# Low-rank gate product of the decay step moved to split float32r operands

A Trainium2 kernel in raw Bass, reviewed for correctness before it was run.

## The reference

~~~python
import math
import jax, jax.numpy as jnp
from jax import lax
import numpy as np
D_MODEL = 1024
BATCH = 1
SEQ = 512
DEPTH = 1
DEC_BATCH = 8
DEC_SEQ = 8
PAST_LEN = 4096
PAGE_SIZE = 128
GLA_HEADS = 4
GLA_DK = (D_MODEL // 2) // GLA_HEADS
GLA_DV = D_MODEL // GLA_HEADS
GLA_GATE_RANK = 16
GLA_TAU = 16.0
HGRN_EXPAND = 128
HGRN_HEADS = D_MODEL // HGRN_EXPAND
HGRN_DV = D_MODEL // HGRN_HEADS
LB_FLOOR = 1e-20
D_FF = ((8 * D_MODEL // 3 + 255) // 256) * 256
CHUNK = 64
EPS = 1e-6
SPLIT_SIZES = (
    GLA_HEADS * GLA_DK,
    GLA_HEADS * GLA_DK,
    GLA_HEADS * GLA_DV,
    GLA_HEADS * GLA_DV,
    GLA_GATE_RANK,
    HGRN_HEADS * HGRN_EXPAND,
    HGRN_HEADS * HGRN_EXPAND,
    HGRN_HEADS * HGRN_DV,
    HGRN_HEADS * HGRN_DV,
    D_MODEL,
    D_MODEL,
)
D_IN = sum(SPLIT_SIZES)
kernel_name = "gla_hgrn2_parallel_decoder_step"
def rms_norm(x, w):
    xf = x.astype(jnp.float32)
    y = xf * lax.rsqrt(jnp.mean(xf * xf, axis=-1, keepdims=True) + EPS)
    return (y * w.astype(jnp.float32)).astype(x.dtype)
def chunked_gated_linear(q, k, v, log_a, s0):
    B, L, H, dk = q.shape
    dv = v.shape[-1]
    c = math.gcd(L, CHUNK)
    n = L // c
    def to_chunks(t):
        return t.astype(jnp.float32).reshape(B, n, c, H, t.shape[-1]).transpose(1, 0, 3, 2, 4)
    causal = jnp.tril(jnp.ones((c, c), dtype=bool))[None, None, :, :, None]
    def step(S, inp):
        qc, kc, vc, gc = inp
        b = jnp.cumsum(gc, axis=2)
        o_inter = jnp.einsum('bhtk,bhkv->bhtv', qc * jnp.exp(b), S)
        diff = b[:, :, :, None, :] - b[:, :, None, :, :]
        decay = jnp.where(causal, jnp.exp(jnp.where(causal, diff, 0.0)), 0.0)
        scores = jnp.einsum('bhtk,bhsk,bhtsk->bhts', qc, kc, decay)
        o = o_inter + jnp.einsum('bhts,bhsv->bhtv', scores, vc)
        b_last = b[:, :, -1:, :]
        S_new = jnp.exp(b_last[:, :, 0, :])[..., None] * S + jnp.einsum(
            'bhsk,bhsv->bhkv', kc * jnp.exp(b_last - b), vc)
        return S_new, o
    S_fin, o = lax.scan(step, s0.astype(jnp.float32),
                        (to_chunks(q), to_chunks(k), to_chunks(v), to_chunks(log_a)))
    o = o.transpose(1, 0, 3, 2, 4).reshape(B, L, H, dv)
    return o, S_fin
def head_norm_gate(o, w, gate):
    y = o * lax.rsqrt(jnp.mean(o * o, axis=-1, keepdims=True) + EPS) * w.astype(jnp.float32)
    B, L, H, d = o.shape
    g = jax.nn.silu(gate.astype(jnp.float32)).reshape(B, L, H, d)
    return (y * g).reshape(B, L, H * d)
def token_mix(h, w_in_l, w_lr2_l, b_lr_l, gla_onorm_l, log_lb_l, log1m_lb_l,
              hgrn_onorm_l, w_out_l, s_gla, s_hg):
    B, L, _ = h.shape
    split_points = [int(p) for p in np.cumsum(SPLIT_SIZES)[:-1]]
    proj = h @ w_in_l
    (gq, gk, gv, gg, glr, hq, hf, hi, hg, ga, gb) = jnp.split(proj, split_points, axis=-1)
    q = gq.reshape(B, L, GLA_HEADS, GLA_DK) * (GLA_DK ** -0.5)
    k = gk.reshape(B, L, GLA_HEADS, GLA_DK)
    v = gv.reshape(B, L, GLA_HEADS, GLA_DV)
    log_a = jax.nn.log_sigmoid((glr @ w_lr2_l + b_lr_l).astype(jnp.float32)) / GLA_TAU
    log_a = log_a.reshape(B, L, GLA_HEADS, GLA_DK)
    o_gla, s_gla_new = chunked_gated_linear(q, k, v, log_a, s_gla)
    o_gla = head_norm_gate(o_gla, gla_onorm_l, gg)
    z = hf.astype(jnp.float32)
    log_f = jnp.logaddexp(log_lb_l, log1m_lb_l + jax.nn.log_sigmoid(z))
    key = jnp.exp(log1m_lb_l + jax.nn.log_sigmoid(-z))
    q2 = hq.reshape(B, L, HGRN_HEADS, HGRN_EXPAND)
    k2 = key.reshape(B, L, HGRN_HEADS, HGRN_EXPAND)
    lf = log_f.reshape(B, L, HGRN_HEADS, HGRN_EXPAND)
    v2 = hi.reshape(B, L, HGRN_HEADS, HGRN_DV)
    o_hg, s_hg_new = chunked_gated_linear(q2, k2, v2, lf, s_hg)
    o_hg = head_norm_gate(o_hg, hgrn_onorm_l, hg)
    merged = (jax.nn.sigmoid(ga.astype(jnp.float32)) * o_gla
              + jax.nn.sigmoid(gb.astype(jnp.float32)) * o_hg).astype(h.dtype)
    return merged @ w_out_l, s_gla_new, s_hg_new
def swiglu(h, w_ffn_in_l, w_ffn_out_l):
    a, u = jnp.split(h @ w_ffn_in_l, 2, axis=-1)
    return (jax.nn.silu(a) * u) @ w_ffn_out_l
def setup_inputs(seed: int = 0) -> dict:
    key = jax.random.key(seed)
    ks = jax.random.split(key, 16)
    f32 = jnp.float32
    nrm = lambda k, s, sc: jax.random.normal(k, s, f32) * sc
    gain = lambda k, s: 1.0 + 0.05 * jax.random.normal(k, s, f32)
    return {
        "x_prompt": nrm(ks[0], (BATCH, SEQ, D_MODEL), 1.0),
        "x_sample": nrm(ks[1], (DEC_BATCH, DEC_SEQ, D_MODEL), 1.0),
        "state_gla": nrm(ks[2], (DEPTH, DEC_BATCH, GLA_HEADS, GLA_DK, GLA_DV), 0.5),
        "state_hgrn": nrm(ks[3], (DEPTH, DEC_BATCH, HGRN_HEADS, HGRN_EXPAND, HGRN_DV), 0.5),
        "norm_mix_pre": gain(ks[4], (DEPTH, D_MODEL)),
        "norm_mix_post": gain(ks[5], (DEPTH, D_MODEL)),
        "norm_ffn_pre": gain(ks[6], (DEPTH, D_MODEL)),
        "norm_ffn_post": gain(ks[7], (DEPTH, D_MODEL)),
        "w_in": nrm(ks[8], (DEPTH, D_MODEL, D_IN), D_MODEL ** -0.5),
        "gla_w_lr2": nrm(ks[9], (DEPTH, GLA_GATE_RANK, GLA_HEADS * GLA_DK), GLA_GATE_RANK ** -0.5),
        "gla_b_lr": nrm(ks[10], (DEPTH, GLA_HEADS * GLA_DK), 0.1),
        "gla_onorm": gain(ks[11], (DEPTH, GLA_DV)),
        "hgrn_lb": nrm(ks[12], (DEPTH, HGRN_HEADS * HGRN_EXPAND), 0.5),
        "hgrn_onorm": gain(ks[13], (DEPTH, HGRN_DV)),
        "w_out": nrm(ks[14], (DEPTH, D_MODEL, D_MODEL), D_MODEL ** -0.5),
        "w_ffn_in": nrm(jax.random.fold_in(ks[15], 0), (DEPTH, D_MODEL, 2 * D_FF), D_MODEL ** -0.5),
        "w_ffn_out": nrm(jax.random.fold_in(ks[15], 1), (DEPTH, D_FF, D_MODEL), D_FF ** -0.5),
    }
def reference(x_prompt, x_sample, state_gla, state_hgrn, norm_mix_pre, norm_mix_post,
              norm_ffn_pre, norm_ffn_post, w_in, gla_w_lr2, gla_b_lr, gla_onorm,
              hgrn_lb, hgrn_onorm, w_out, w_ffn_in, w_ffn_out):
    sm = jax.nn.softmax(hgrn_lb.astype(jnp.float32), axis=0)
    lb = jnp.cumsum(sm, axis=0) - sm[0:1]
    lb = jnp.clip(lb, 0.0, 1.0 - 1e-6)
    log_lb = jnp.log(jnp.maximum(lb, LB_FLOOR))
    log1m_lb = jnp.log1p(-lb)
    B = x_prompt.shape[0]
    zero_gla = jnp.zeros((B, GLA_HEADS, GLA_DK, GLA_DV), jnp.float32)
    zero_hg = jnp.zeros((B, HGRN_HEADS, HGRN_EXPAND, HGRN_DV), jnp.float32)
    xp, xs = x_prompt, x_sample
    gla_p, gla_s, hg_p, hg_s = [], [], [], []
    for l in range(DEPTH):
        def layer(x, s_gla, s_hg):
            m, s_gla_new, s_hg_new = token_mix(
                rms_norm(x, norm_mix_pre[l]), w_in[l], gla_w_lr2[l], gla_b_lr[l],
                gla_onorm[l], log_lb[l], log1m_lb[l], hgrn_onorm[l], w_out[l], s_gla, s_hg)
            h = x + rms_norm(m, norm_mix_post[l])
            f = swiglu(rms_norm(h, norm_ffn_pre[l]), w_ffn_in[l], w_ffn_out[l])
            return h + rms_norm(f, norm_ffn_post[l]), s_gla_new, s_hg_new
        xp, sgp, shp = layer(xp, zero_gla, zero_hg)
        xs, sgs, shs = layer(xs, state_gla[l], state_hgrn[l])
        gla_p.append(sgp); gla_s.append(sgs); hg_p.append(shp); hg_s.append(shs)
    return (xp, xs, jnp.stack(gla_p), jnp.stack(gla_s), jnp.stack(hg_p), jnp.stack(hg_s))
_drawn_inputs = setup_inputs
def setup_inputs(seed=0):
    import zlib
    import numpy as np
    out = dict(_drawn_inputs(seed))
    spreads = {}
    factors = {}
    for name, (base, spread) in spreads.items():
        noise = np.random.default_rng([zlib.crc32(name.encode()), seed]).standard_normal(out[name].shape)
        drawn = base * np.exp(spread * noise) if base else spread * noise
        out[name] = __import__('jax').numpy.asarray(drawn.astype(out[name].dtype))
    for name, factor in factors.items():
        out[name] = (out[name] * factor).astype(out[name].dtype)
    return out
~~~

## The kernel before

This version passed the check below.

Parts that the change does not touch are left out, as marked.

~~~python
from contextlib import ExitStack
import concourse.bass as bass
import concourse.mybir as mybir
ALU = mybir.AluOpType
ACT = mybir.ActivationFunctionType
F32 = mybir.dt.float32
F32R = mybir.dt.float32r
I32 = mybir.dt.int32
P = 128
D = 1024
KT = D // P
TP, NB, SL = 512, 8, 8
TS = NB * SL
T = TP + TS
HT = T // 2
C = 128
NC = TP // C
NT = NC + 1
GH, HH = 4, 8
GR, DVG = 16, 256
FF = 2816
FT = FF // P
EPS = 1e-6
TAU = 16.0
LEVELS = (1, 2, 4, 8, 16, 32, 64)
STRIP = 32
NL = len(LEVELS)
TURNS = [(a, b) for a in range(4) for b in range(4)]
DVE_TURNS = 2
G = GH
ENDS = [0]
for _w in (512, 512, 1024, 1024, GR, 1024, 1024, 1024, 1024, 1024, 1024):
    ENDS.append(ENDS[-1] + _w)
GQ, GK, GV, GG, GLR, HQ, HF, HI, HG, GA, GB = ENDS[:-1]
UNITS = [(HF, 256, 0), (HF, 256, 1), (GK, 128, 0), (GQ, 128, 0), (HQ, 256, 0), (HQ, 256, 1),
# ... lines 36 to 38 left out
NU = len(UNITS)
V0, GATE0 = 6, 10
V_ORDER = (0, 1, 4, 2, 3)
V_BANK = {0: 2, 1: 3, 4: 4, 2: 0, 3: 1}
X_BANK = (0, 4, 2, 0, 6)
X_PARTS = ((0, 0, P), (1, 0, P), (2, 0, HT - 2 * P), (2, HT - 2 * P, P), (3, 0, P), (4, 0, TS))
NX = len(X_PARTS)
FIRST_X = 3
UB = 1 + G * NU
UC = UB + D // P
HALF = D // 2
KPAIRS = FT // 2
ND = 2 * KPAIRS
ORDER = (NC, 0, 1, 2, 3)
OUT_BANK = ((0, 1, 2, 3, 4), (5, 6, 7, 0, 1))
TURN_BANK = (2, 4, 6, 2, 4)
SET = ((6, 7, 2, 3), (0, 1, 4, 5))
F_BANK = {(0, 4): 6, (0, 0): 7, (0, 1): 2, (0, 2): 3, (0, 3): 0, (1, 4): 1, (1, 0): 4, (1, 1): 5, (1, 2): 6, (1, 3): 7}
PRODUCTS = {"p1": ("a11", "u0"), "p2": ("a12", "d0"), "p3": ("a11", "u1"), "p4": ("a12", "d1"),
# ... lines 58 to 60 left out
TURN = ("m1", "m6", "m7", "m5", "m2", "m4", "m3")
PLAIN = 2
PAIR_ORDER = ([(0, "p1"), (0, "p3"), (0, "p2"), (0, "p4"), (1, "p3"), (1, "p4"), (1, "p1"), (1, "p2")]
              + [(0, m) for m in ("p5", "p6", "p7", "p8")] + [(1, m) for m in ("p5", "p7", "p6", "p8")]
              + [(i, m) for i in range(PLAIN, FT) for m in TURN])
PRODUCT_NO = {im: r for r, im in enumerate(PAIR_ORDER)}
BANK = {"p1": 0, "p2": 0, "p3": 1, "p4": 1, "p5": 2, "p6": 2, "p7": 3, "p8": 3, "m1": 0, "m2": 0, "m5": 1, "m3": 1, "m6": 2, "m7": 3, "m4": 3}
STARTS = ("p1", "p3", "p5", "p7", "m1", "m5", "m6", "m7")
FIRST = {(0, "w0"): 1, (0, "w1"): 2, (1, "w1"): 3, (1, "w0"): 4}
GROUPS = ("g0", "g3", "g2", "g1")
GROUP_OF = {"u0": ("w0", 0), "d0": ("w0", 1), "u1": ("w1", 0), "d1": ("w1", 1), "b11": ("g0", 0), "b21": ("g0", 1), "t2": ("g3", 0), "t4": ("g3", 1), "b22": ("g1", 0), "t1": ("g2", 0), "t3": ("g2", 1)}
X_ORDER = ("a11", "a12", "a21", "a22", "s2", "s1", "s3", "s4")
X_PLACE = {"a21": 6, "a11": 0, "a12": 1, "a22": 2, "s1": 3, "s2": 4, "s3": 5, "s4": 6}
# ... lines 74 to 84 left out
GSLOT, GOWNER, SPARE = group_slots()
D_SLOTS = (SPARE, GSLOT[FT - 1, "g2"], GSLOT[FT - 1, "g0"], GSLOT[FT - 1, "g3"])
NRAW, NSPL = 2, 3
NOW = {2: ["decay"], 6: ["level0"], 8: ["level1"], 9: ["level2"],
       10: ["level3"], 11: ["level4"], 12: ["level5"], 13: ["level6"], 15: ["ds0", "ds1"],
       16: ["o0", "o1"], 17: ["o2", "o3"]}
LATE = {0: ["ss0", "ss1"], 1: ["ss2", "ss3"], 3: ["norm1", "norm2"], 4: ["norm0"]}
LAST = {0: ["ss0", "ss1"], 1: ["ss2", "ss3"], 2: ["norm1", "norm2", "norm0"]}
NTAIL = 3
# ... lines 94 to 96 left out
SLOTS = [(j, n) for j in range(G + 1) for n in range(NU if j < G else NTAIL)]
NO, PLACE, USES = {}, {}, [0, 0]
# ... lines 99 to 110 left out
def build(nc, x_prompt, x_sample, state_gla, state_hgrn, norm_mix_pre, norm_mix_post, norm_ffn_pre,
# ... lines 112 to 114 left out
    def sb(name, shape, dt=F32, on=None):
        return (on or keep).enter_context(nc.sbuf_tensor(name, shape, dt))
    def sem(name):
        return keep.enter_context(nc.semaphore(name))
# ... lines 119 to 131 left out
    ps = keep.enter_context(nc.psum_tensor("ps", [P, 8, 512], F32))
    def proj(u):
        return ps[:, 2 * (u % 2):2 * (u % 2) + 2, 0:HT]
    def out_bank(half, c):
        return ps[:, OUT_BANK[half][c], :]
    def slot(j, name):
        first = 4 + 2 * PLACE[j, name][0]
        return ps[:, first:first + 2, :].rearrange("p a b -> p (a b)")
    def halves(ap):
        return ap.rearrange("p (a b) -> p a b", a=2)
    w_raw = [sem(f"w_raw{i}") for i in range(NRAW)]
    w_hi = sem("w_hi")
    w_lo = sem("w_lo")
    low_s = sem("low_s")
    unit_done = sem("unit_done")
    unit_free = sem("unit_free")
    step_done = sem("step_done")
    step_free = [sem("step_free0"), sem("step_free1")]
    small = sem("small")
    consts = sem("consts")
    setup = sem("setup")
    x_in = [sem(f"x_in{c}") for c in range(NT)]
    gain_in = sem("gain_in")
    sum_1 = sem("sum_1")
    gain_row = sem("gain_row")
    squared = sem("squared")
    scaled = sem("scaled")
# ... lines 159 to 218 left out
    def split_hi(u, nk=KT):
        nc.scalar.activation(w_hi_t[:, u % NSPL, 0:nk, :], w_raw_t[:, u % NRAW, 0:nk, :],
                             ACT.Copy).then_inc(w_hi, 1)
    def split_lo(u, nk=KT):
        nc.vector.tensor_tensor(w_lo_t[:, u % NSPL, 0:nk, :], w_raw_t[:, u % NRAW, 0:nk, :],
                                w_hi_t[:, u % NSPL, 0:nk, :].bitcast(F32), ALU.subtract).then_inc(w_lo, 1)
    def unit_passes(u, out, hi, lo, nk=KT, first=True, last=True, ready=None):
        todo = [(w, x, k) for k in range(nk) for w, x in ((w_lo_t, hi), (w_hi_t, lo), (w_hi_t, hi))]
# ... lines 227 to 237 left out
    A = lambda name, shape, dt=F32: sb(name, shape, dt, sa)
    Am = A("Am", [P, NC * 3, C])
    As = A("As", [P, 3, TS])
    O = A("O", [P, 4, T])
    QT = A("QT", [P, 2, 3, T])
    T3, Q = QT[:, 0, :, :], QT[:, 1, :, :]
    Gt = A("Gt", [P, 4, T])
    E2_at = nc.sbuf_base
    E2 = A("E2", [P, 2, T])
    B = A("B", [P, 3, T])
    Z = A("Z", [P, 3, T])
    K_at = nc.sbuf_base
    K = A("K", [P, 3, T])
    glr = A("glr", [4 * GR, T])
    wlr4 = A("wlr4", [4 * GR, GH * P])
    mask = A("mask", [P, NL, C // 2])
    k_t_at = nc.sbuf_base
    k_t = A("k_t", [P, NT, 3 * P])
    v_t = A("v_t", [P, NT, 4 * P])
    sp_t = A("sp_t", [P, NC, 4 * P])
    ssg = h_t[:, 0:2, :].rearrange("p a (b v) -> p (a b) v", v=DVG)
    ssh = h_t[:, 2:4, :].rearrange("p a (b h v) -> p (a b) h v", h=2, v=P)
    blr4 = A("blr4", [P, GH])
    ones = A("ones", [P, P])
    ones_r = A("ones_r", [P, P], F32R)
    rowm = A("rowm", [P, 2 * NB])
    tick = A("tick", [1, 1])
# ... lines 265 to 315 left out
    def out_hi(act, u):
        act.wait_ge(w_raw[u % NRAW], loaded(u))
        act.activation(out_w(u, True), rows(w_raw_t[:, u % NRAW, :, :]), ACT.Copy).then_inc(w_hi, 1)
    def out_lo(dve, u):
        dve.wait_ge(w_hi, u + 1)
        dve.tensor_tensor(out_w(u, False), rows(w_raw_t[:, u % NRAW, :, :]), out_w(u, True).bitcast(F32), ALU.subtract).then_inc(w_lo, 1)
    def out_part(pe, u, c, kk, first, last):
        half, kp = divmod(u - UB, KT // 2)
# ... lines 324 to 329 left out
        return ins
    head_of = (0, 0, 1, 2)
    def state_places(i):
        n, w = (2, DVG) if i < 2 else (4, P)
        return [(4 * g + (2 * i if i < 2 else 0) + a, 512 * g + a * w) for a in range(n) for g in range(2)]
    def ss_rows(i, b):
        first = TS * (i % 2) + 32 * (b // 4)
        return slice(first, first + 32)
    def second(ap, L):
        return ap.rearrange("p (n b) -> p n b", b=2 * L)[:, :, L:2 * L]
    E2_round = nc.alloc_sbuf_tensor_at("E2_round", [P, 2, T], F32R, offset=E2_at)
    K_round = nc.alloc_sbuf_tensor_at("K_round", [P, 3, T], F32R, offset=K_at)
    k_t_round = nc.alloc_sbuf_tensor_at("k_t_round", [P, 3, T], F32R, offset=k_t_at)
    sa.close()
    a32 = sb("a32", [P, FT, T])
    xe_hi = sb("xe_hi", [P, 3, 2 * T], F32R)
    xe_lo = sb("xe_lo", [P, 3, 2 * T], F32R)
    w2_hi = sb("w2_hi", [P, 12, P], F32R)
    w2_lo = sb("w2_lo", [P, 12, P], F32R)
    work = sb("work", [P, 5 * T])
    fa = work[:, 0:2 * T].rearrange("p (a n) -> p a n", a=2)
    fu = work[:, 2 * T:4 * T].rearrange("p (a n) -> p a n", a=2)
    fs = work[:, 4 * T:5 * T]
    part = sb("part", [P, 2, NT])
    blocks = ExitStack()
    block = blocks.enter_context(nc.Block())
    @block.sync
    def _(sp):
        for c in range(NT):
            if c == 3:
                load_unit(sp, 0, win_v[:, :, GLR:GLR + P])
            if c == NC:
                load_unit(sp, 1, win_v[:, :, UNITS[0][0]:UNITS[0][0] + P])
            sp.dma_start(xt[c][0:tok(c), :], xp_v[c] if c < NC else xs_v).then_inc(x_in[c], 16)
        for t, v in ((gain[:, 1, :], hgrn_lb),
                     (onm[:, 0:2], gla_onorm), (onm[:, 2:3], hgrn_onorm), (blr4[:, :], gla_b_lr),
                     *((wlr4[i * GR:(i + 1) * GR, :], gla_w_lr2.rearrange("o r d -> (o r) d")) for i in range(4))):
            sp.dma_start(t, v).then_inc(small, 16)
        for j in range(G):
            for n, (col, width, t) in enumerate(UNITS):
                if j == 0 and n == 0:
                    continue
                u = j * NU + n + 1
                sp.wait_ge(w_lo, u)
                if col == "v":
                    load_values(sp, u, j, t)
                else:
                    first = j * width + col + t * P
                    load_unit(sp, u, win_v[:, :, first:first + P])
        for u in range(UB, UB + 5):
            sp.wait_ge(w_lo, u)
            load_out(sp, u)
    @block.gpsimd
    def _(pool):
# ... lines 384 to 388 left out
        pool.wait_ge(consts, n)
        nc.gpsimd.affine_select(out=ident[:], in_=ident[:], compare_op=ALU.not_equal, fill=1.0, base=0,
                                pattern=[[-1, P]], channel_multiplier=1).then_inc(consts, 1)
        n += 1
        nc.gpsimd.tensor_copy(ones_r[:, :], ones[:, :]).then_inc(consts, 1)
        n += 1
        pool.wait_ge(w_raw[0], loaded(0))
        nc.gpsimd.tensor_copy(w_hi_t[:, 0, :, :], w_raw_t[:, 0, :, :]).then_inc(w_hi, 1)
        pool.wait_ge(w_hi, 1)
        nc.gpsimd.tensor_tensor(w_hi_t[:, 0, :, GR:2 * GR], w_raw_t[:, 0, :, 0:GR], w_hi_t[:, 0, :, 0:GR].bitcast(F32),
                                ALU.subtract).then_inc(low_s, 1)
        pool.wait_ge(low_s, 1)
        nc.gpsimd.tensor_copy(w_hi_t[:, 0, :, 2 * GR:4 * GR], w_hi_t[:, 0, :, 0:2 * GR].bitcast(F32)).then_inc(w_lo, 2)
        pool.wait_ge(w_raw[1], loaded(1))
        nc.gpsimd.tensor_copy(w_hi_t[:, 1, :, :], w_raw_t[:, 1, :, :]).then_inc(w_hi, 1)
        pool.wait_ge(w_hi, 2)
        nc.gpsimd.tensor_tensor(w_lo_t[:, 1, :, :], w_raw_t[:, 1, :, :], w_hi_t[:, 1, :, :].bitcast(F32), ALU.subtract).then_inc(w_lo, 1)
        pool.wait_ge(consts, n)
        for i, L in enumerate(LEVELS):
            m = mask[:, i, :].rearrange("p (a r) -> p a r", r=L)
            nc.gpsimd.affine_select(out=m, in_=m, compare_op=ALU.is_ge, fill=0.0, base=0,
                                    pattern=[[-2 * L, C // 2 // L], [0, L]], channel_multiplier=1).then_inc(consts, 1)
            n += 1
            pool.wait_ge(consts, n)
            nc.gpsimd.affine_select(out=m, in_=m, compare_op=ALU.is_ge, fill=0.0, base=L - 1,
# ... lines 414 to 422 left out
        pool.wait_ge(consts, n)
        nc.gpsimd.tensor_tensor(rowm[:, 0:NB], rowm[:, 0:NB], rowm[:, NB:2 * NB], ALU.add).then_inc(consts, 1)
        n += 1
        for t in (Am[:], As[:]):
            nc.gpsimd.memset(t, 0.0).then_inc(consts, 1)
            n += 1
        assert n == CONSTS, n
# ... lines 430 to 434 left out
        def store_states(j):
# ... lines 436 to 443 left out
            if in_parts(j):
                pool.wait_ge(sq_hi, j + 1)
                for h in (1, 2):
                    nc.gpsimd.tensor_tensor(square_part(j, h, False), norm_rows(j)[h - 1], square_part(j, h, True).bitcast(F32),
                                            ALU.subtract).then_inc(sq_lo, 1)
            for i in range(2):
                pool.wait_ge(ss_s, j * 4 + 3 + i)
                pool.dma_start(head(hgrn_v(hgrn_sample), 2 * j + i), ssh[:, :, i, :]).then_inc(st_out, 16)
        def add_squares(j):
            pool.wait_ge(o_sq, j * 4 + 2)
            nc.gpsimd.tensor_tensor(E2[:, 0, :], E2[:, 0, :], E2[:, 1, :], ALU.add).then_inc(sq_sum, 1)
            if in_parts(j):
                pool.wait_ge(sq_sum, summed(j) - 2)
                nc.gpsimd.tensor_copy(square_part(j, 0, True), E2[:, 0, :]).then_inc(sq_sum, 1)
                pool.wait_ge(sq_sum, summed(j) - 1)
                nc.gpsimd.tensor_tensor(square_part(j, 0, False), E2[:, 0, :], square_part(j, 0, True).bitcast(F32),
                                        ALU.subtract).then_inc(sq_sum, 1)
        pool.wait_ge(x_hi_s, NX)
        nc.gpsimd.tensor_copy(x_both[:, :, 0:TS], x_hi[:, :, TP:T].bitcast(F32)).then_inc(both_s, 1)
        pool.wait_ge(x_lo_s, NX)
        nc.gpsimd.tensor_copy(x_both[:, :, TS:P], x_lo[:, :, TP:T].bitcast(F32)).then_inc(both_s, 1)
        pool.wait_ge(w_lo, 8)
        load_states(0)
        for j in range(G - 1):
# ... lines 468 to 472 left out
    def _(act):
# ... lines 474 to 486 left out
        def main_part(i):
            act.wait_ge(turned, X_PARTS[i][0] + 1)
            act.activation(x_hi[:, :, x_cols(i)], x_turned(i), ACT.Copy).then_inc(x_hi_s, 1)
        square_sum(0)
        inverse_root(0, 1)
# ... lines 492 to 497 left out
        main_part(2)
        square_sum(3)
        inverse_root(3, 4)
        act.wait_ge(x_lo_s, FIRST_X)
        main_part(3)
        square_sum(NC)
        inverse_root(NC, NT)
        main_part(4)
        act.wait_ge(w_raw[2 % NRAW], loaded(2))
        act.wait_ge(w_lo, 3)
        split_hi(2)
        main_part(5)
        act.wait_ge(small, 16 * 8)
        act.wait_ge(lb_d, 1)
        act.activation(lb[:, 1, :], lb[:, 1, :], ACT.Exp).then_inc(lb_a, 1)
        act.wait_ge(lb_d, 2)
        act.activation(lb[:, 5, :], lb[:, 5, :], ACT.Ln, scale=-1.0, bias=one_c[:, :]).then_inc(lb_a, 1)
        act.wait_ge(unit_done, 1)
        act.activation(halves(glr[:, :]), glr_out[0:4 * GR], ACT.Copy).then_inc(unit_free, 1)
        def step(j, name):
            act.wait_ge(step_done, NO[j, name] + 1)
            return slot(j, name)
        def freed(ins, j, name):
            ins.then_inc(step_free[PLACE[j, name][0]], 1)
        def evacuate(j, n):
            src = proj(j * NU + n + 1)
            act.wait_ge(unit_done, j * NU + n + 2)
            if n < 2:
                act.activation(halves(Z[:, 1 + n, :]), src, ACT.Copy).then_inc(unit_free, 1)
            elif n == 2:
                act.activation(halves(K[:, 0, :]), src, ACT.Copy).then_inc(unit_free, 1)
            elif n < 6:
                act.activation(halves(Q[:, n - 3, :]), src, ACT.Copy,
                               scale=float(P) ** -0.5 if n == 3 else 1.0).then_inc(unit_free, 1)
            elif n % 2 == 0:
                act.wait_ge(gate_s, j * 4 + (n - GATE0) // 2 + 1)
                act.activation(halves(E2[:, 0, :]), src, ACT.Sigmoid).then_inc(unit_free, 1)
            else:
                act.activation(halves(E2[:, 1, :]), src, ACT.Sigmoid)
                act.activation(halves(Gt[:, (n - GATE0) // 2, :]), src, ACT.Copy).then_inc(unit_free, 1)
                act.drain().then_inc(gate_in, 1)
        def spread(h):
            for b in range(NB):
                ins = act.activation(kblk[h][:, b, :], k_t[:, NC, h * P:(h + 1) * P], ACT.Copy, scale=rowm[:, b:b + 1])
            ins.then_inc(kblk_s, 1)
        def values(j, i):
# ... lines 544 to 548 left out
            if c < NC:
                ins = act.activation(v_t[:, c, :], ps[:, V_BANK[c], :], ACT.Copy)
                if i == 1:
                    ins.then_inc(unit_free, 3)
                if i == NT - 1:
                    ins.then_inc(unit_free, 1)
            else:
                act.activation(v_swap_t[0:TS, :], ps[TS:P, V_BANK[c], :], ACT.Copy)
                act.activation(v_swap_t[TS:P, :], ps[0:TS, V_BANK[c], :], ACT.Copy).then_inc(v_swap, 1)
        def output(j, d):
            freed(act.activation(O[:, d, :], step(j, f"o{d}")[:, 0:T], ACT.Copy), j, f"o{d}")
# ... lines 560 to 585 left out
        def early_hi(k):
            act.activation(x_hi[:, k, 0:TP], merged[:, k, 0:TP], ACT.Copy)
            act.activation(x_both[:, k, 0:TS], merged[:, k, TP:T], ACT.Copy).then_inc(m_hi, 1)
        def keys(j):
            act.wait_ge(l_dve, j + 1)
# ... lines 591 to 598 left out
                act.activation(token_rows(a, b), Q[STRIP * a:STRIP * (a + 1), :, 0:TP].rearrange("p h (c t) -> p h c t", t=C)[:, :, :, STRIP * b:STRIP * (b + 1)], ACT.Copy)
            act.drain().then_inc(k_act, 1)
        for j, n in SLOTS[:G * NU]:
            if j < G:
                u = j * NU + n + 3
                act.wait_ge(w_raw[u % NRAW], loaded(u))
                act.wait_ge(unit_done, u - 2)
                split_hi(u)
                if n == 7 and j > 0:
                    act.wait_ge(merged_s, j + 1)
                if n > 0 and not V0 < n <= GATE0:
                    evacuate(j, n - 1)
                if n == GATE0 - 1:
                    values(j, 0)
                    values(j, 1)
                if n == GATE0:
                    for i in range(2, NT):
                        values(j, i)
            if n == 0 and 0 < j < G:
                evacuate(j - 1, NU - 1)
                act.preload_act_table_set("natural_log_exp_and_others")
            if j < G:
                if n == 3:
                    decays(j)
                if n == 5:
# ... lines 624 to 681 left out
    def _(dve):
        dve.memset(eps_c[:, :], EPS)
        dve.memset(one_c[:, :], 1.0)
        dve.memset(stat[:, :, :], 1.0).then_inc(setup, 1)
        dve.drain().then_inc(unit_free, 1)
        dve.drain().then_inc(step_free[0], 1)
        dve.drain().then_inc(step_free[1], 1)
# ... lines 689 to 695 left out
        def rest_part(i):
            dve.wait_ge(x_hi_s, i + 1)
            dve.tensor_tensor(x_lo[:, :, x_cols(i)], x_turned(i), x_hi[:, :, x_cols(i)].bitcast(F32), ALU.subtract).then_inc(x_lo_s, 1)
        dve.wait_ge(x_in[1], 16)
        dve.drain()
# ... lines 701 to 703 left out
        scale_x(1)
        scale_x(2)
        rest_part(0)
        rest_part(1)
        rest_part(2)
        scale_x(3)
        rest_part(3)
        scale_x(NC)
        rest_part(4)
        rest_part(5)
        dve.wait_ge(w_hi, 3)
        split_lo(2)
        dve.wait_ge(small, 16 * 8)
        dve.tensor_tensor(lb[:, 1, :], gain[:, 1, :], gain[:, 1, :], ALU.subtract).then_inc(lb_d, 1)
        dve.wait_ge(lb_a, 1)
        dve.reciprocal(lb[:, 2, :], lb[:, 1, :])
        dve.drain()
        dve.tensor_tensor(lb[:, 1, :], lb[:, 1, :], lb[:, 2, :], ALU.mult)
        dve.drain()
        dve.tensor_tensor(lb[:, 3, :], lb[:, 1, :], lb[:, 1, :], ALU.subtract)
        dve.drain()
        dve.tensor_scalar(lb[:, 5, :], lb[:, 3, :], 0.0, 1.0 - 1e-6, ALU.max, ALU.min)
        dve.drain()
        dve.tensor_scalar(lb[:, 4, :], lb[:, 5, :], 1e-20, None, ALU.max).then_inc(lb_d, 1)
        dve.wait_ge(lb_a, 2)
        def step(j, name):
            dve.wait_ge(step_done, NO[j, name] + 1)
            return slot(j, name)
        def freed(ins, j, name):
            ins.then_inc(step_free[PLACE[j, name][0]], 1)
        def blocks_of(t, L):
            if L > SL:
                return t[:, :, 0:TP].rearrange("p h (n b) -> p h n b", b=L)
            return t[:, :, :].rearrange("p h (n b) -> p (h n) b", b=L)
        def log_decays(j):
            dve.wait_ge(z_abs, j + 1)
            dve.scalar_tensor_tensor(B[:, :, :], Z[:, :, :], 0.0, T3[:, :, :], ALU.min, ALU.subtract)
            dve.drain()
            if j > 0:
                dve.wait_ge(step_done, NO[j - 1, "norm2"] + 1)
            dve.tensor_tensor(K[:, 1:3, :], B[:, 1:3, :], Z[:, 1:3, :], ALU.subtract).then_inc(l_dve, 1)
        def block_decays(j):
            dve.wait_ge(l2_act, j + 1)
# ... lines 747 to 758 left out
        def level_next(j, i):
            step(j, f"level{i}")
            L = LEVELS[i]
# ... lines 762 to 776 left out
        def level_take(j, i):
# ... lines 778 to 780 left out
            L = LEVELS[i]
# ... lines 782 to 864 left out
        def early_lo(k):
            dve.wait_ge(m_hi, k + 1)
            dve.tensor_tensor(x_lo[:, k, 0:TP], merged[:, k, 0:TP], x_hi[:, k, 0:TP].bitcast(F32), ALU.subtract)
            dve.tensor_tensor(x_both[:, k, TS:P], merged[:, k, TP:T], x_both[:, k, 0:TS].bitcast(F32), ALU.subtract).then_inc(m_lo, 1)
        def gated(j, d):
            dve.wait_ge(o_sq, j * 4 + d + 2)
            dve.tensor_tensor(O[:, d:d + 2, :], O[:, d:d + 2, :], Gt[:, d:d + 2, :], ALU.mult)
            dve.drain()
        for j, n in SLOTS:
            if j < G:
                if n == 7:
                    level_next(j, 0)
                if 8 < n < 8 + NL:
                    level_next(j, n - 8)
                if n == 7 + NL:
                    turn_blocks(j)
                if n == 16:
                    states(j)
                dve.wait_ge(w_hi, j * NU + n + 4)
                split_lo(j * NU + n + 3)
                if n == GATE0:
                    dve.wait_ge(v_swap, j + 1)
                    freed(dve.tensor_tensor(v_t[:, NC, :], ps[:, V_BANK[NC], :], v_swap_t[:, :], ALU.add), j, "v")
                if n == 4:
                    log_decays(j)
                if n == 6:
                    block_decays(j)
                if n == 7:
                    if j == 0:
                        dve.wait_ge(consts, CONSTS)
                    first_take(j)
                if 8 < n < 8 + NL:
                    level_take(j, n - 8)
# ... lines 898 to 947 left out
    def _(pe):
# ... lines 949 to 978 left out
        for _ in range(4):
            nc.tensor.matmul(ps[:, 0, 0:P], ones[:, :], ones[:, :], start=True, stop=True)
        pe.wait_ge(w_lo, 2)
        pe.wait_ge(x_lo_s, FIRST_X)
        low_rank(0)
        turn_x(3)
        pe.wait_ge(x_lo_s, FIRST_X + 1)
        pe.wait_ge(w_lo, 3)
        first_unit(0)
        pe.wait_ge(x_lo_s, NX)
        low_rank(1).then_inc(unit_done, 1)
        first_unit(1).then_inc(unit_done, 1)
        def do_step(j, name):
            s = slot(j, name)
            where, uses = PLACE[j, name]
            pe.wait_ge(step_free[where], uses + 1)
            if name == "decay":
                for q in range(2):
                    m = nc.tensor.matmul(s[:, q * 512:q * 512 + HT], wlr4[2 * GR * q:2 * GR * (q + 1), j * P:(j + 1) * P],
                                         glr[2 * GR * q:2 * GR * (q + 1), q * HT:(q + 1) * HT], start=True, stop=True)
            elif name == "level0":
                pe.wait_ge(lvl, j * (NL + 1) + 1)
                for a in range(3 * NT):
                    c, h = divmod(a, 3)
                    for t in range(0, tok(c), STRIP):
                        cols = slice(c * C + t, c * C + t + STRIP)
                        m = nc.tensor.matmul(s[t:t + STRIP, 2 * a * STRIP:2 * (a + 1) * STRIP], K[:, h, cols], QT[:, :, h, cols], start=True, stop=True)
            elif name[:5] == "level":
                i = int(name[5:])
                L = LEVELS[i]
                pe.wait_ge(lvl, j * (NL + 1) + i + 1)
                for a in range(3 * NC):
# ... lines 1011 to 1090 left out
        def value_unit(j, q):
            u = j * NU + V0 + q + 1
            pe.wait_ge(w_lo, u + 2)
            if q == 0:
                pe.wait_ge(unit_free, u)
                pe.wait_ge(both_s, 2)
            hi, lo = (rows(t[:, u % NSPL, :, :]) for t in (w_hi_t, w_lo_t))
            for i, c in enumerate(V_ORDER):
# ... lines 1099 to 1101 left out
                if q == 0 and i == 3:
                    pe.wait_ge(unit_free, u + 1)
                todo = []
                for kk in range(2):
# ... lines 1106 to 1115 left out
        for j, n in SLOTS:
            if j < G and V0 <= n < GATE0:
                value_unit(j, n - V0)
            elif 0 < j < G or j == 0 and n > 0:
                u = j * NU + n + 1
                pe.wait_ge(unit_free, u)
                pe.wait_ge(w_lo, u + 2)
                unit_passes(u, proj(u), xh, xl).then_inc(unit_done, 1)
            elif j == G and n < 3:
                pe.wait_ge(unit_free, UB)
                pe.wait_ge(m_lo, 2 * n + 2)
                pe.wait_ge(w_lo, UB + n + 2)
                for c in range(NC):
                    for kk in range(2):
# ... lines 1130 to 1262 left out
    LAST = ORDER[-1]
    SIDES = (slice(0, HALF // 2), slice(HALF // 2, HALF))
    f_last = [ps[:, F_BANK[1, LAST], SIDES[0]], ps[:, F_BANK[0, 1], SIDES[1]]]
    XM = TP - HT
    @block.sync
    def _(sp):
# ... lines 1269 to 1277 left out
        for u in range(UB + 5, UC):
            sp.wait_ge(w_lo, u)
            load_out(sp, u)
            if u == UB + 5:
# ... lines 1282 to 1287 left out
        sp.dma_start(g_pre, norm_ffn_pre.partition_broadcast(P).rearrange("p o d -> p (o d)")).then_inc(g_pre_in, 16)
        sp.wait_ge(w_lo, UC)
        load_pair(1, 1, FF + P)
        sp.wait_ge(w_lo, UC + 1)
        load_pair(1, 0, P)
        for i in range(2, FT):
# ... lines 1294 to 1317 left out
    def _(pool):
        pool.wait_ge(unit_done, UB + 3)
        pool.wait_ge(pair_raw[1], 32)
        nc.gpsimd.tensor_copy(group(1, "w1", True), group_raw(1, "w1")).then_inc(pool_hi, 1)
        pool.wait_ge(x_free, 2)
        nc.gpsimd.tensor_copy(group(1, "w0", True), group_raw(1, "w0")).then_inc(pool_hi, 1)
    @block.scalar
    def _(act):
# ... lines 1326 to 1329 left out
        for g in ("w0", "w1"):
            act.activation(group(0, g, True), group_raw(0, g), ACT.Copy).then_inc(plain_hi, 1)
        act.wait_ge(out_done, NT)
        out_hi(act, UB + 7)
        def out_square(half, c):
# ... lines 1335 to 1337 left out
            if c == NC:
                act.activation(low_rows, src[TS:2 * TS, :], ACT.Copy).then_inc(m_low, 1)
                act.wait_ge(m_sum, half + 1)
                src = m_sample[half]
# ... lines 1342 to 1359 left out
        def x_copy(c):
            act.wait_ge(h_turn, c + 1)
            act.activation(mt[:, :, c * P:c * P + tok(c)], turned_tile(c), ACT.Copy).then_inc(x_tok, 1)
        def first_x_hi(x, parts=1):
            act.drain()
            for i in range(parts):
                k = slice(i * 4 // parts, (i + 1) * 4 // parts)
                act.activation(operand(x, True)[:, k, :], x_raw[x][:, k, :], ACT.Copy).then_inc(a_hi, 1)
        def front(i):
            act.wait_ge(product, PRODUCT_NO[i, "m1"] + 1)
            if i >= 2:
                act.wait_ge(act_s, i - 1)
            act.activation(fa[:, i % 2, HT:T], bank(i, "m1"), ACT.Copy).then_inc(m1_s, 1)
        def corner(i):
            act.wait_ge(product, PRODUCT_NO[i, "m2"] + 1)
            act.activation(fa[:, i % 2, 0:HT], bank(i, "m2"), ACT.Copy).then_inc(c11_s, 1)
        def sum_hi(k, x):
            act.wait_ge(s_rest, k)
            act.activation(operand(x, True), sums[x], ACT.Copy).then_inc(xs_hi, 1)
        def group_hi(i, g):
            if reused(i, g):
# ... lines 1381 to 1383 left out
            else:
                act.wait_ge(t_s, 3 * (i - PLAIN) + 3)
            act.activation(group(i, g, True), group_raw(i, g), ACT.Copy).then_inc(g_hi, 1)
        def gate(i):
            act.wait_ge(c21_s, i - PLAIN + 1)
# ... lines 1389 to 1391 left out
        def plain_gate(i):
# ... lines 1393 to 1395 left out
            act.activation(fs[:, 0:HT], bank(i, "p1"), ACT.Silu)
            act.activation(fs[:, HT:T], bank(i, "p5"), ACT.Silu).then_inc(sig_s, 1)
        def h_root(c):
            out_square(1, c)
# ... lines 1400 to 1421 left out
        for x in ("a21", "a22"):
            act.activation(operand(x, True), x_raw[x], ACT.Copy).then_inc(xs_hi, 1)
        sum_hi(1, "s2")
        sum_hi(1, "s1")
# ... lines 1426 to 1442 left out
        def rows_hi(n):
# ... lines 1444 to 1446 left out
            else:
                act.wait_ge(d_done, n - 3)
            act.activation(d_ring(n, True), w_raw_t[:, n % NRAW, :, :], ACT.Copy).then_inc(d_hi, 1)
        def act_hi(n):
            if n < 6:
# ... lines 1452 to 1454 left out
            for kk in range(2):
                k = 2 * (n % KPAIRS) + kk
                if n < KPAIRS:
                    act.wait_ge(act_s, k + 1)
                act.activation(act_tile(n, kk)[:, 0:T], a32[:, k, :], ACT.Copy).then_inc(k_hi, 1)
        group_hi(FT - 1, "g1")
        front(FT - 1)
# ... lines 1462 to 1471 left out
        def squares(half):
            for i, t in enumerate(ORDER if half == 0 else ORDER[:-1]):
# ... lines 1474 to 1479 left out
                else:
                    act.wait_ge(f_done, 4 * half + 1)
                    act.activation(f_two[0:TS, 1, :], src[TS:2 * TS, :], ACT.Copy).then_inc(s_lo, 1)
                    act.wait_ge(s_sum, half + 1)
                    src = f_half[:, t, :] if half == 0 else f_two[:, 0, :]
# ... lines 1485 to 1513 left out
    def _(dve):
        def group_lo(i, g):
# ... lines 1516 to 1519 left out
            dve.tensor_tensor(group(i, g, False), group_raw(i, g), group(i, g, True).bitcast(F32),
                              ALU.subtract).then_inc(first_lo if (i, g) in FIRST else g_lo, 1)
        def weight_sums(i, parts=(0, 1, 2)):
            q = raw_pair(i).rearrange("p u (s k) n -> p (u s) k n", s=2)
            if 0 in parts:
                dve.wait_ge(pair_raw[i % 2], 32 * (i // 2 + 1))
                dve.tensor_tensor(w_sums[:, 0:2, :, :], q[:, 2:4, :, :], q[:, 0:3:2, :, :], ALU.subtract).then_inc(t_s, 1)
                dve.drain()
            if 1 in parts:
                dve.tensor_tensor(w_sums[:, 2, :, :], q[:, 3, :, :], w_sums[:, 0, :, :], ALU.subtract).then_inc(t_s, 1)
                dve.drain()
                dve.tensor_tensor(w_sums[:, 3, :, :], q[:, 1, :, :], w_sums[:, 2, :, :], ALU.subtract).then_inc(t_s, 1)
        def operand_lo(x):
            src = x_raw[x] if x in x_raw else sums[x]
            dve.tensor_tensor(operand(x, False), src, operand(x, True).bitcast(F32), ALU.subtract).then_inc(xs_lo, 1)
        out_lo(dve, UB + 6)
        group_lo(0, "w0")
# ... lines 1537 to 1587 left out
        for i in range(2):
            k = slice(2 * i, 2 * i + 2)
            dve.wait_ge(a_hi, i + 1)
            dve.tensor_tensor(operand("a11", False)[:, k, :], x_raw["a11"][:, k, :], operand("a11", True)[:, k, :].bitcast(F32),
                              ALU.subtract).then_inc(a11_lo if i == 0 else xs_lo, 1)
        normed(3)
        dve.wait_ge(a_hi, 3)
# ... lines 1595 to 1604 left out
        dve.drain()
        x_sum("s2", sums["s1"], ALU.subtract, x_raw["a11"], rest).then_inc(s_rest, 1)
        for k, x in enumerate(("a21", "a22")):
            dve.wait_ge(xs_hi, k + 1)
            operand_lo(x)
        x_sum("s3", x_raw["a11"], ALU.subtract, x_raw["a21"], whole).then_inc(s_rest, 1)
        for k, x in ((3, "s2"), (4, "s1")):
            dve.wait_ge(xs_hi, k)
            operand_lo(x)
        dve.tensor_tensor(sums["s4"], x_raw["a12"], sums["s2"], ALU.subtract).then_inc(s_rest, 1)
        weight_sums(2, (1, 2))
        dve.wait_ge(xs_hi, 5)
# ... lines 1617 to 1624 left out
        def plain_gated(i):
# ... lines 1626 to 1628 left out
            dve.tensor_tensor(a32[:, i, 0:HT], fs[:, 0:HT], bank(i, "p3"), ALU.mult)
            dve.tensor_tensor(a32[:, i, HT:T], fs[:, HT:T], bank(i, "p7"), ALU.mult).then_inc(act_s, 1)
        def upper_sum(i):
            dve.wait_ge(m1_s, i - PLAIN + 1)
            add_up(i, "m6", fu[:, i % 2, 0:HT], fa[:, i % 2, HT:T]).then_inc(u2_s, 1)
        def lower_sum(i):
            dve.drain()
            add_up(i, "m7", fu[:, i % 2, HT:T], fu[:, i % 2, 0:HT]).then_inc(v_s, 1)
        def lower_right(i):
            dve.drain()
            add_up(i, "m5", fu[:, i % 2, HT:T], fu[:, i % 2, HT:T]).then_inc(c22_s, 1)
        def lower_left(i):
            add_up(i, "m4", fa[:, i % 2, HT:T], fu[:, i % 2, 0:HT]).then_inc(c21_s, 1)
        def upper_right(i):
            dve.drain()
# ... lines 1644 to 1878 left out
CONSTS = 7 + 1 + 2 * NL + 3
SETUP = 1
_INS = ["x_prompt", "x_sample", "state_gla", "state_hgrn", "norm_mix_pre", "norm_mix_post", "norm_ffn_pre",
        "norm_ffn_post", "w_in", "gla_w_lr2", "gla_b_lr", "gla_onorm", "hgrn_lb", "hgrn_onorm", "w_out",
        "w_ffn_in", "w_ffn_out"]
_BY_FEATURE = ("norm_mix_pre", "gla_b_lr", "gla_onorm", "hgrn_lb", "hgrn_onorm")
_OUTS = [((1, 512, 1024), "float32"), ((8, 8, 1024), "float32"), ((1, 1, 4, 128, 256), "float32"),
         ((1, 8, 4, 128, 256), "float32"), ((1, 1, 8, 128, 128), "float32"), ((1, 8, 8, 128, 128), "float32")]
def kernel(**inputs):
# ... lines 1888 to 1893 left out
    for name in _INS:
# ... lines 1895 to 1899 left out
        args.append(nc.dram_tensor(f"in_{name}_dram", a.shape, _mybir.dt.from_np(a.dtype), kind="ExternalInput").ap())
    for i, (shape, dtype) in enumerate(_OUTS):
        dt = _mybir.dt.from_np(_np.dtype(dtype))
        args.append(nc.dram_tensor(f"out_{i}_dram", shape, dt, kind="ExternalOutput").ap())
# ... lines 1904 to 1907 left out
~~~

## The change

The low-rank decay product ran as fp32 matmuls with 32 contraction rows per half. It now becomes one 96-row float32r matmul per half. The rows hold rounded gate times rounded weight, gate remainder times rounded weight, and rounded gate times weight remainder, so a single pass keeps close to fp32 accuracy. The raw weight is staged in the space of `K`, which is not needed until its first evacuation. ScalarE makes the rounded parts, VectorE the remainders, and three new semaphores order them.

~~~diff
--- before.py
+++ after.py
@@ -142,8 +142,11 @@
     w_raw = [sem(f"w_raw{i}") for i in range(NRAW)]
     w_hi = sem("w_hi")
     w_lo = sem("w_lo")
     low_s = sem("low_s")
+    glr_lo = sem("glr_lo")
+    wlr_hi = sem("wlr_hi")
+    wlr_lo = sem("wlr_lo")
     unit_done = sem("unit_done")
     unit_free = sem("unit_free")
     step_done = sem("step_done")
     step_free = [sem("step_free0"), sem("step_free1")]
@@ -247,10 +250,10 @@
     B = A("B", [P, 3, T])
     Z = A("Z", [P, 3, T])
     K_at = nc.sbuf_base
     K = A("K", [P, 3, T])
-    glr = A("glr", [4 * GR, T])
-    wlr4 = A("wlr4", [4 * GR, GH * P])
+    glr = A("glr", [6 * GR, T], F32R)
+    wlr = A("wlr", [6 * GR, GH * P], F32R)
     mask = A("mask", [P, NL, C // 2])
     k_t_at = nc.sbuf_base
     k_t = A("k_t", [P, NT, 3 * P])
     v_t = A("v_t", [P, NT, 4 * P])
@@ -338,8 +341,10 @@
     def second(ap, L):
         return ap.rearrange("p (n b) -> p n b", b=2 * L)[:, :, L:2 * L]
     E2_round = nc.alloc_sbuf_tensor_at("E2_round", [P, 2, T], F32R, offset=E2_at)
     K_round = nc.alloc_sbuf_tensor_at("K_round", [P, 3, T], F32R, offset=K_at)
+    wlr_raw = nc.alloc_sbuf_tensor_at("wlr_raw", [6 * GR, GH * P], F32, offset=K_at)
+    second_rows, third_rows = slice(2 * GR, 4 * GR), slice(4 * GR, 6 * GR)
     k_t_round = nc.alloc_sbuf_tensor_at("k_t_round", [P, 3, T], F32R, offset=k_t_at)
     sa.close()
     a32 = sb("a32", [P, FT, T])
     xe_hi = sb("xe_hi", [P, 3, 2 * T], F32R)
@@ -362,9 +367,9 @@
                 load_unit(sp, 1, win_v[:, :, UNITS[0][0]:UNITS[0][0] + P])
             sp.dma_start(xt[c][0:tok(c), :], xp_v[c] if c < NC else xs_v).then_inc(x_in[c], 16)
         for t, v in ((gain[:, 1, :], hgrn_lb),
                      (onm[:, 0:2], gla_onorm), (onm[:, 2:3], hgrn_onorm), (blr4[:, :], gla_b_lr),
-                     *((wlr4[i * GR:(i + 1) * GR, :], gla_w_lr2.rearrange("o r d -> (o r) d")) for i in range(4))):
+                     *((wlr_raw[i * GR:(i + 1) * GR, :], gla_w_lr2.rearrange("o r d -> (o r) d")) for i in range(6))):
             sp.dma_start(t, v).then_inc(small, 16)
         for j in range(G):
             for n, (col, width, t) in enumerate(UNITS):
                 if j == 0 and n == 0:
@@ -397,9 +402,10 @@
         pool.wait_ge(w_hi, 1)
         nc.gpsimd.tensor_tensor(w_hi_t[:, 0, :, GR:2 * GR], w_raw_t[:, 0, :, 0:GR], w_hi_t[:, 0, :, 0:GR].bitcast(F32),
                                 ALU.subtract).then_inc(low_s, 1)
         pool.wait_ge(low_s, 1)
-        nc.gpsimd.tensor_copy(w_hi_t[:, 0, :, 2 * GR:4 * GR], w_hi_t[:, 0, :, 0:2 * GR].bitcast(F32)).then_inc(w_lo, 2)
+        for rows_no in (second_rows, third_rows):
+            nc.gpsimd.tensor_copy(w_hi_t[:, 0, :, rows_no], w_hi_t[:, 0, :, 0:2 * GR].bitcast(F32)).then_inc(w_lo, 1)
         pool.wait_ge(w_raw[1], loaded(1))
         nc.gpsimd.tensor_copy(w_hi_t[:, 1, :, :], w_raw_t[:, 1, :, :]).then_inc(w_hi, 1)
         pool.wait_ge(w_hi, 2)
         nc.gpsimd.tensor_tensor(w_lo_t[:, 1, :, :], w_raw_t[:, 1, :, :], w_hi_t[:, 1, :, :].bitcast(F32), ALU.subtract).then_inc(w_lo, 1)
@@ -506,15 +512,15 @@
         act.wait_ge(w_raw[2 % NRAW], loaded(2))
         act.wait_ge(w_lo, 3)
         split_hi(2)
         main_part(5)
-        act.wait_ge(small, 16 * 8)
+        act.wait_ge(small, 16 * 10)
         act.wait_ge(lb_d, 1)
         act.activation(lb[:, 1, :], lb[:, 1, :], ACT.Exp).then_inc(lb_a, 1)
         act.wait_ge(lb_d, 2)
         act.activation(lb[:, 5, :], lb[:, 5, :], ACT.Ln, scale=-1.0, bias=one_c[:, :]).then_inc(lb_a, 1)
         act.wait_ge(unit_done, 1)
-        act.activation(halves(glr[:, :]), glr_out[0:4 * GR], ACT.Copy).then_inc(unit_free, 1)
+        act.activation(halves(glr[:, :]), glr_out[0:6 * GR], ACT.Copy).then_inc(unit_free, 1)
         def step(j, name):
             act.wait_ge(step_done, NO[j, name] + 1)
             return slot(j, name)
         def freed(ins, j, name):
@@ -524,8 +530,10 @@
             act.wait_ge(unit_done, j * NU + n + 2)
             if n < 2:
                 act.activation(halves(Z[:, 1 + n, :]), src, ACT.Copy).then_inc(unit_free, 1)
             elif n == 2:
+                if j == 0:
+                    act.wait_ge(wlr_lo, 1)
                 act.activation(halves(K[:, 0, :]), src, ACT.Copy).then_inc(unit_free, 1)
             elif n < 6:
                 act.activation(halves(Q[:, n - 3, :]), src, ACT.Copy,
                                scale=float(P) ** -0.5 if n == 3 else 1.0).then_inc(unit_free, 1)
@@ -607,8 +615,10 @@
                 if n == 7 and j > 0:
                     act.wait_ge(merged_s, j + 1)
                 if n > 0 and not V0 < n <= GATE0:
                     evacuate(j, n - 1)
+                if j == 0 and n == 1:
+                    act.activation(wlr[:, :], wlr_raw[:, :], ACT.Copy).then_inc(wlr_hi, 1)
                 if n == GATE0 - 1:
                     values(j, 0)
                     values(j, 1)
                 if n == GATE0:
@@ -712,9 +722,9 @@
         rest_part(4)
         rest_part(5)
         dve.wait_ge(w_hi, 3)
         split_lo(2)
-        dve.wait_ge(small, 16 * 8)
+        dve.wait_ge(small, 16 * 10)
         dve.tensor_tensor(lb[:, 1, :], gain[:, 1, :], gain[:, 1, :], ALU.subtract).then_inc(lb_d, 1)
         dve.wait_ge(lb_a, 1)
         dve.reciprocal(lb[:, 2, :], lb[:, 1, :])
         dve.drain()
@@ -725,8 +735,10 @@
         dve.tensor_scalar(lb[:, 5, :], lb[:, 3, :], 0.0, 1.0 - 1e-6, ALU.max, ALU.min)
         dve.drain()
         dve.tensor_scalar(lb[:, 4, :], lb[:, 5, :], 1e-20, None, ALU.max).then_inc(lb_d, 1)
         dve.wait_ge(lb_a, 2)
+        dve.wait_ge(unit_free, 2)
+        dve.tensor_tensor(halves(glr[second_rows, :]), glr_out[second_rows], halves(glr[second_rows, :].bitcast(F32)), ALU.subtract).then_inc(glr_lo, 1)
         def step(j, name):
             dve.wait_ge(step_done, NO[j, name] + 1)
             return slot(j, name)
         def freed(ins, j, name):
@@ -881,8 +893,11 @@
                 if n == 16:
                     states(j)
                 dve.wait_ge(w_hi, j * NU + n + 4)
                 split_lo(j * NU + n + 3)
+                if j == 0 and n == 1:
+                    dve.wait_ge(wlr_hi, 1)
+                    dve.tensor_tensor(wlr[third_rows, :], wlr_raw[third_rows, :], wlr[third_rows, :].bitcast(F32), ALU.subtract).then_inc(wlr_lo, 1)
                 if n == GATE0:
                     dve.wait_ge(v_swap, j + 1)
                     freed(dve.tensor_tensor(v_t[:, NC, :], ps[:, V_BANK[NC], :], v_swap_t[:, :], ALU.add), j, "v")
                 if n == 4:
@@ -992,11 +1007,13 @@
             s = slot(j, name)
             where, uses = PLACE[j, name]
             pe.wait_ge(step_free[where], uses + 1)
             if name == "decay":
+                if j == 0:
+                    pe.wait_ge(glr_lo, 1)
+                    pe.wait_ge(wlr_lo, 1)
                 for q in range(2):
-                    m = nc.tensor.matmul(s[:, q * 512:q * 512 + HT], wlr4[2 * GR * q:2 * GR * (q + 1), j * P:(j + 1) * P],
-                                         glr[2 * GR * q:2 * GR * (q + 1), q * HT:(q + 1) * HT], start=True, stop=True)
+                    m = nc.tensor.matmul(s[:, q * 512:q * 512 + HT], wlr[:, j * P:(j + 1) * P], glr[:, q * HT:(q + 1) * HT], start=True, stop=True)
             elif name == "level0":
                 pe.wait_ge(lvl, j * (NL + 1) + 1)
                 for a in range(3 * NT):
                     c, h = divmod(a, 3)
~~~

## The check

The check is the build for the chip, then a run in the instruction-level simulator with its race detector on. The run must end, and the outputs must be finite and agree with the reference within bounds. The ways it can end:

A. it passes
B. a data race: two accesses to the same memory (SBUF, PSUM or DRAM) that nothing orders, a PSUM bank conflict among them
C. a semaphore race: a wait that different increments can meet, or an increment or clear that is not ordered with a wait and can change what the wait sees
D. deadlock or hang: instructions wait on each other for ever, whether the build finds the cycle, the simulator stops, or the run times out
E. NaN or inf turns up in an output or on the way
F. wrong values: finite, but they differ from the reference by more than the check allows
G. a read of memory that was never written or still holds another tile's data, or an access out of bounds
H. the build refuses the kernel: no space, an operand or instruction that the hardware rules do not allow, or a check of the builder such as low-precision accumulation
I. the chip stops the program with an error

## The review, before the run

**PSUM source `glr_out`, the first risk.** VectorE is now a second reader. ScalarE's copy still increments `unit_free`, and unit 2 passes `pe.wait_ge(unit_free, u)` without waiting for `glr_lo`. If `glr_out` lay in banks 0–1, unit 2 (`proj(2)`) would overwrite it under VectorE.
- It cannot lie there. `low_rank(0)` comes before `turn_x(3)`, and `X_BANK[3]` is 0, so tile 3 fills banks 0–1 with 8 × 128 fp32.
- Banks 2–3 still hold tile 2, whose fourth part is waited for only afterwards.
- Banks 4–5 are free after `pe.wait_ge(x_lo_s, FIRST_X)`. These are step-slot banks.
- The first step is "decay" at n = 2. It now waits for `glr_lo` before its matmul, and every later slot use follows on PE.

**`unit_free >= 2` on VectorE.** The opening drain gives 1 and the gate copy gives 2. This matches PE's own numbering, so the wait means that `glr` has been written. The in-place subtraction touches rows 32:64 only, with one PSUM operand and equal start partitions.

**`w_lo`.** One increment of 2 becomes two increments of 1 on in-order Pool instructions. SP first waits for 2 (u = 2), and PE waits for 2 before `low_rank(0)`. Nobody waits for 1. Unit 1 still brings the count to 3. The copies fill columns 32:64 and 64:96 from 0:32 after `low_s`, so they do not overlap.

**`small`.** Four plus six DMAs at 16 each make 160, and both visible waits became `16 * 10`.

**`wlr_raw` over `K`.** It takes 512 × 4 = 2048 bytes. `K[:, 0, :]` is 2304 bytes, so `K[:, 1:3, :]` is untouched.
- Six DMAs write rows 0:96, all of the rows read.
- ScalarE reads it after `small`, and VectorE reads rows 64:96 after `wlr_hi`.
- ScalarE overwrites it in `evacuate(0, 2)` only after `act.wait_ge(wlr_lo, 1)`.
- Any set-up scratch sharing those bytes would race with the DMA. None is visible, but parts of the layout are not shown.

**Deadlock.**
- VectorE at n = 1 needs ScalarE's `split_hi(4)`, the evacuation of unit 1 and the weight copy. Those need unit 4 loaded (`w_lo >= 4`, already given by `split_lo(2)`) and `unit_done >= 2`.
- PE's decay needs VectorE's n = 1 work.
- ScalarE at n = 3 needs `wlr_lo` and unit 3, which PE issues before or beside the decay.
- The earlier VectorE wait on `unit_free` needs `lb_d = 2`, already incremented, and `low_rank(1)`, whose `x_lo_s` parts are finished. There is no cycle.

**Operands.** `glr` and `wlr` are float32r, written only by instructions with float32r output. Bytes per partition are unchanged. The contraction is 96 rows from partition 0, N = 288 fits one bank, and M = 128. Partition starts 32 and 64 with 32 rows each are aligned. For j > 0 the operands stay resident and unchanged.

**Numerics.** Each 32-row group holds the products of x with the high and low parts of the low-rank input weight, and `gla_w_lr2` is repeated six times to match. The groups give g_hi·w_hi + g_lo·w_hi + g_hi·w_lo; the dropped term is second order.

**Least trusted place.** `low_rank`, which is unchanged and not shown, must produce at least 96 output rows. The slice `glr_out[0:4 * GR]` in the old code suggests a taller tensor, and the loaded unit is 128 columns wide, so full-width stationary data is likely. If it stopped at 64, rows 64:96 would hold stale tile data. A hidden early user of the `K` bytes comes second.

Chances: A 84, B 6, C 1, D 1, E 1, F 3, G 2, H 2, I 0.

Forecast: A

## The result

The version passed the check. It also gave the right result on a Trainium2 chip.

## An earlier try

An earlier version of this change failed with a semaphore race:

~~~text
SemaphoreRace: Activation (I-443) increments semaphore 109:unit_free from 2 to 3 and is not ordered after PE (I-2377)'s wait for it >= 2, which can be met by DVE (I-1283) (incremented it to 2) and also by this update: on hardware the wait may pass after either.
~~~

From that version to this one:

~~~diff
--- before.py
+++ after.py
@@ -137,19 +137,19 @@
     def slot(j, name):
         first = 4 + 2 * PLACE[j, name][0]
         return ps[:, first:first + 2, :].rearrange("p a b -> p (a b)")
     def halves(ap):
         return ap.rearrange("p (a b) -> p a b", a=2)
     w_raw = [sem(f"w_raw{i}") for i in range(NRAW)]
     w_hi = sem("w_hi")
     w_lo = sem("w_lo")
     low_s = sem("low_s")
-    glr_hi = sem("glr_hi")
+    glr_lo = sem("glr_lo")
     wlr_hi = sem("wlr_hi")
     wlr_lo = sem("wlr_lo")
     unit_done = sem("unit_done")
     unit_free = sem("unit_free")
     step_done = sem("step_done")
     step_free = [sem("step_free0"), sem("step_free1")]
     small = sem("small")
     consts = sem("consts")
     setup = sem("setup")
@@ -513,19 +513,19 @@
         act.wait_ge(w_lo, 3)
         split_hi(2)
         main_part(5)
         act.wait_ge(small, 16 * 10)
         act.wait_ge(lb_d, 1)
         act.activation(lb[:, 1, :], lb[:, 1, :], ACT.Exp).then_inc(lb_a, 1)
         act.wait_ge(lb_d, 2)
         act.activation(lb[:, 5, :], lb[:, 5, :], ACT.Ln, scale=-1.0, bias=one_c[:, :]).then_inc(lb_a, 1)
         act.wait_ge(unit_done, 1)
-        act.activation(halves(glr[:, :]), glr_out[0:6 * GR], ACT.Copy).then_inc(glr_hi, 1)
+        act.activation(halves(glr[:, :]), glr_out[0:6 * GR], ACT.Copy).then_inc(unit_free, 1)
         def step(j, name):
             act.wait_ge(step_done, NO[j, name] + 1)
             return slot(j, name)
         def freed(ins, j, name):
             ins.then_inc(step_free[PLACE[j, name][0]], 1)
         def evacuate(j, n):
             src = proj(j * NU + n + 1)
             act.wait_ge(unit_done, j * NU + n + 2)
             if n < 2:
@@ -730,20 +730,20 @@
         dve.drain()
         dve.tensor_tensor(lb[:, 1, :], lb[:, 1, :], lb[:, 2, :], ALU.mult)
         dve.drain()
         dve.tensor_tensor(lb[:, 3, :], lb[:, 1, :], lb[:, 1, :], ALU.subtract)
         dve.drain()
         dve.tensor_scalar(lb[:, 5, :], lb[:, 3, :], 0.0, 1.0 - 1e-6, ALU.max, ALU.min)
         dve.drain()
         dve.tensor_scalar(lb[:, 4, :], lb[:, 5, :], 1e-20, None, ALU.max).then_inc(lb_d, 1)
         dve.wait_ge(lb_a, 2)
-        dve.wait_ge(glr_hi, 1)
-        dve.tensor_tensor(halves(glr[second_rows, :]), glr_out[second_rows], halves(glr[second_rows, :].bitcast(F32)), ALU.subtract).then_inc(unit_free, 1)
+        dve.wait_ge(unit_free, 2)
+        dve.tensor_tensor(halves(glr[second_rows, :]), glr_out[second_rows], halves(glr[second_rows, :].bitcast(F32)), ALU.subtract).then_inc(glr_lo, 1)
         def step(j, name):
             dve.wait_ge(step_done, NO[j, name] + 1)
             return slot(j, name)
         def freed(ins, j, name):
             ins.then_inc(step_free[PLACE[j, name][0]], 1)
         def blocks_of(t, L):
             if L > SL:
                 return t[:, :, 0:TP].rearrange("p h (n b) -> p h n b", b=L)
             return t[:, :, :].rearrange("p h (n b) -> p (h n) b", b=L)
@@ -1003,18 +1003,19 @@
         pe.wait_ge(x_lo_s, NX)
         low_rank(1).then_inc(unit_done, 1)
         first_unit(1).then_inc(unit_done, 1)
         def do_step(j, name):
             s = slot(j, name)
             where, uses = PLACE[j, name]
             pe.wait_ge(step_free[where], uses + 1)
             if name == "decay":
                 if j == 0:
+                    pe.wait_ge(glr_lo, 1)
                     pe.wait_ge(wlr_lo, 1)
                 for q in range(2):
                     m = nc.tensor.matmul(s[:, q * 512:q * 512 + HT], wlr[:, j * P:(j + 1) * P], glr[:, q * HT:(q + 1) * HT], start=True, stop=True)
             elif name == "level0":
                 pe.wait_ge(lvl, j * (NL + 1) + 1)
                 for a in range(3 * NT):
                     c, h = divmod(a, 3)
                     for t in range(0, tok(c), STRIP):
                         cols = slice(c * C + t, c * C + t + STRIP)
~~~

## Which parts matter

Each of these was run through the same check:

- the change without its part at lines 401 to 510 (from `nc.gpsimd.tensor_copy(w_hi_t[:, 0, :, 2 * GR:4 * GR], w_hi_t[:, 0, :, `) of the kernel before: passed the check

## Why

**The count on `unit_free`.** The earlier try decides this place. There VectorE's subtraction raised `unit_free` to 2, while ScalarE's `evacuate(0, 0)` raised the same semaphore and waited only for `unit_done`. PE's wait for 2 before unit 2 could therefore be met by either engine's update, which is what the tool reported. On hardware, PE could then have gone on before VectorE had read `glr_out`.

In this version VectorE's opening drain gives 1 and ScalarE's gate copy gives 2:

`act.activation(halves(glr[:, :]), glr_out[0:6 * GR], ACT.Copy).then_inc(unit_free, 1)`

The evacuation that gives 3 comes later on the same engine. Whichever update satisfies a wait for 2, the gate copy is done. VectorE relies on the same count with `dve.wait_ge(unit_free, 2)`.

**The second reader of `glr_out`.** `unit_free` no longer says that VectorE has finished with `glr_out`; `glr_lo` does. PE takes `pe.wait_ge(glr_lo, 1)` before the first decay matmul, so every later PE write comes after the subtraction. Only PE work before that matmul could overwrite `glr_out`, and unit 2 is such work, in banks 0 and 1. Unit 3 may be too, in banks 2 and 3, which unit 1 fills first; `first_unit(0)` runs between the two `low_rank` calls. The definition of `glr_out` is not printed. `turn_x(3)`, issued between the two `low_rank` calls, starts at bank 0 by `X_BANK` and its 8 × 128 fp32 values fill banks 0 and 1, so `glr_out` cannot sit there. The pass with the race detector agrees. VectorE raises `wlr_lo` later in its program order than the subtraction of rows 32:64, so PE's wait for `wlr_lo` should order the decay matmul after it as well; no run drops the `glr_lo` wait.

**`wlr_raw` over `K`.** The staged weight takes 512 × 4 = 2048 bytes of the 2304 bytes of `K[:, 0, :]`. ScalarE reads it and raises `wlr_hi`; VectorE then reads rows 64:96 and raises `wlr_lo`. ScalarE writes `K[:, 0, :]` in `evacuate(0, 2)` only after `act.wait_ge(wlr_lo, 1)`. Among the printed waits, nothing else covers this:
- Unit 3 needs `w_lo` at 5, which `split_lo(3)` in slot 0 gives.
- Loading unit 6 needs `w_lo` at 6, which `split_lo(4)` in slot 1 gives.
- VectorE's read of `wlr_raw` comes just after `split_lo(4)`.

PE's own wait for `wlr_lo` comes with the decay step, and the printed loop issues unit 3 first in that slot. Without ScalarE's wait, nothing printed would order the overwrite after that read (not run).

**`small`.** Ten DMAs give 160. The run without lines 401 to 510 keeps ScalarE's old wait for 128 and passed. ScalarE's next wait is `lb_d`, which VectorE raises only after its own wait for 160. ScalarE's read of `wlr_raw` is therefore still behind all six weight DMAs.

**The third row group.** The same run also leaves out the copy into columns 64:96. By the copy before it, those columns then keep the rounded raw columns from `GLR + 64`, which are `hq` features 48 to 79. Rows 64:96 of `glr` would then be foreign but finite. They meet only the weight remainders in `wlr[third_rows, :]`, and the check still passed.

**What is not settled.** The check is too loose to show that the third group is right. Neither it nor the chip result shows whether `low_rank` fills rows 64:96 as meant. No run measures whether the copy improves accuracy.

## On a chip

The Trainium2 run gave the right result, so nothing is open about that run's outcome within the bounds. A simulator pass alone would leave open the real timing of PE, ScalarE and VectorE in PSUM, where the Trainium skill's page "PSUM — Partial Sum Buffer" says that two engines in one bank and quadrant at once raise an error. How the chip rounds float32r, on which the split depends, is stated by nothing shown.

## The review in hindsight

The forecast was right. The deciding step was to notice that unit 2 passes its `unit_free` wait without `glr_lo`, to place `glr_out` outside banks 0 and 1, and to count "The opening drain gives 1 and the gate copy gives 2." The earlier try failed on exactly that count. The review did not spell out why the count is safe, which is that the second and third increments both come from ScalarE in program order.

One gap lies in the numerics, whose three products were right. The review wrote out the three products and feared stale data in rows 64:96, giving 3 to wrong values and 2 to stale reads. It did not ask how much a wrong third group could change the output. That group is multiplied by weight remainders only, and the run without its column copy passed. The pass therefore does not confirm that part of the argument.

On `small` the review checked that both waits were raised. It did not see that ScalarE is covered anyway by `lb_d`.

## What to carry to other kernels

When a second engine starts to read a buffer, do not simply hand it an increment on a counter that another engine also raises. Check that different increments cannot meet the same wait (here the second and third both come from ScalarE in program order) and that those which meet it imply the finished work, and give the new reader its own semaphore if this does not hold. Then check that each later writer of the buffer is ordered after that reader, or writes elsewhere. When scratch is laid over a later buffer, find the first writer of that buffer and check that it is ordered after every reader and writer of the scratch, on each engine. A pass says little about a small correction term: here a run without the copy that fills that term's operand passed as well.
